# A change to a kernel

A Trainium2 kernel in raw Bass. Each change is traced through the code before it is run; then its result is given, and at the end why.

## The inputs

From the reference program:

~~~python
D_MODEL = 2048
BATCH = 1
SEQ = 256
DEPTH = 1
CTX_LEN = 256
GRID_W = 64
EPS = 1e-6
N_MOD = 6
CONV_DIM = 2048
CONV_WIDTH = 31
DN_HEADS = 16
DN_DK = 128
DN_DV = 128
DN_QK = DN_HEADS * DN_DK
DN_V = DN_HEADS * DN_DV
SHORT_CONV = 5
CHUNK = 64
PEER_HEADS = 8
PEER_KEYS = 128
PEER_EXPERTS = PEER_KEYS * PEER_KEYS
PEER_QDIM = 256
PEER_HALF = PEER_QDIM // 2
PEER_TOPK = 16
PEER_BLOCK = 128
COL_GLU = 2 * CONV_DIM
COL_QKV = 2 * DN_QK + DN_V
COL_Z = DN_V
COL_AB = 4 * DN_HEADS
COL_BR = 2 * D_MODEL
IN_COLS = COL_GLU + COL_QKV + COL_Z + COL_AB + COL_BR
BRANCH_WIDTH = 1024
N_BRANCH = 3
A_HEADS = 8
A_KEY = 128
A_VAL = BRANCH_WIDTH // A_HEADS
A_FDIM = A_HEADS * A_KEY
A_CHUNK = 64
B_HEADS = 8
B_HDIM = BRANCH_WIDTH // B_HEADS
B_CONV = 4
B_C = 8.0
C_HDIM = 64
C_HEADS = BRANCH_WIDTH // C_HDIM
C_GROUPS = 2
C_STATE = 128
C_CONV = 4
C_CHUNK = 128
C_CONV_DIM = BRANCH_WIDTH + 2 * C_GROUPS * C_STATE
IN_COLS_2 = sum(SPLITS)
_first_inputs = second_inputs
def setup_inputs(seed=0):
    out = dict(first_inputs(seed))
    for name, value in second_inputs(seed + 1).items():
        if name != "x":
            out[name + "_2"] = value
    return out
def setup_inputs(seed=0):
    import zlib
    import numpy as np
    out = dict(_drawn_inputs(seed))
    spreads = {}
    factors = {'conv_b': 3.73,
     'conv_ln_g': 2.973,
     'conv_ln_b': 5.666,
     'dn_norm_g': 3.004,
     'ssd_d_2': 28.961}
    for name, (base, spread) in spreads.items():
        noise = np.random.default_rng([zlib.crc32(name.encode()), seed]).standard_normal(out[name].shape)
        drawn = base * np.exp(spread * noise) if base else spread * noise
        out[name] = jnp.asarray(drawn.astype(out[name].dtype))
    for name, factor in factors.items():
        out[name] = (out[name] * factor).astype(out[name].dtype)
    return out
~~~

## The kernel

This version passes the check below. Parts that the changes do not touch are left out, as marked.

~~~python
import concourse.bass as bass
from concourse import mybir
from contextlib import ExitStack, contextmanager
P = 128
D = 2048
KT = D // P
L = 256
EPS = 1e-6
SLOTS = 4
HEADS = 16
SHORT = 5
WIDTH = 31
# ... lines 13 to 33 left out
class ModRows:
# ... lines 35 to 37 left out
        self.k, self.first, self.pieces, self.sums, self.bank = k, first, pieces, sums, bank
# ... lines 39 to 49 left out
        k, c, kt = self.k, m // KT, m % KT
# ... lines 51 to 62 left out
    def columns(self, pe, c):
        pe.wait_ge(self.stepped, KT * (c + 1))
        for m in range(4):
            mm = pe.matmul(self.bank[:, 4 * c + m:4 * c + m + 1], self.total(c)[:, m * P:(m + 1) * P],
                           self.k.ones[:, 0:1], start=True, stop=True)
# ... lines 68 to 73 left out
class Core:
    def __init__(self, nc, ctx, inputs):
        self.nc, self.i = nc, inputs
        sb = lambda name, shape: ctx.enter_context(nc.sbuf_tensor(name, shape, F32))
        sem = lambda name: ctx.enter_context(nc.semaphore(name))
        at = -(-nc.sbuf_base // 32) * 32
# ... lines 80 to 85 left out
        self.ident, self.ones = self.cst[:, 0:P], self.cst[:, P:2 * P]
# ... lines 87 to 92 left out
        self.ps = [ctx.enter_context(nc.psum_tensor(f"bank{b}", [P, 512], F32)) for b in range(8)]
# ... lines 94 to 98 left out
        self.tile_done, self.tile_out = sem("tile_done"), sem("tile_out")
# ... lines 100 to 115 left out
    def sem(self, stage, name):
        self.stage_sems[stage].append(self.nc.alloc_semaphore(name))
        return self.stage_sems[stage][-1]
# ... lines 119 to 132 left out
    def part(self):
        if self.group is not None:
            yield self.group
        else:
            with ExitStack() as stage:
                yield stage, self.opened(stage)
    def t(self, slot, n):
        return self.arena[:, slot:slot + n, :]
    def r(self, slot, n):
        return self.rounded[slot // 8][:, slot % 8:slot % 8 + n, :]
    def halves(self, slot, part, n):
        return self.r(slot, 2 * n).rearrange("p (s m) c -> p s m c", m=2)[:, :, part, :]
# ... lines 145 to 163 left out
    def both_tokens(self, part, kt):
        return flat(self.r(self.quad(kt) + 2 * part, 2))
    def x_part(self, part, kt):
        return self.r(self.quad(kt) + 2 * part, 1)[:, 0, :]
    def kept_x_part(self, part, kt):
        slot = 32 + 4 * kt if kt < 8 else 33 + 4 * (kt - 8)
        return self.r(slot + 2 * part, 1)[:, 0, :]
    def key_tile(self, h):
        return self.t(80, 32)[:, bass.ds(h * 2, 2), :].rearrange("p s c -> p (s c)")
    def value_tile(self, h):
        return self.t(112, 32)[:, bass.ds(h * 2, 2), :].rearrange("p s c -> p (s c)")
    def query_tile(self, h):
        return self.t(160, 16)[:, bass.ds(h, 1), :].rearrange("p s c -> p (s c)")
def half_high(k, act, g, r, q, s):
    act.wait_ge(k.half_loaded[2 * (r % 2) + q], g * 32 + (16 * ((s + r - k.halves_from) // 2) + 16))
    act.activation(k.half(0, r, q), k.raw_half(r, q), ACT.Copy).then_inc(k.hi_done, 1)
# ... lines 180 to 191 left out
def first_stage(k, w, following, side_sync):
# ... lines 193 to 196 left out
    QUARTERS = 4
    ON_PE = (NCH - 2) * QUARTERS
    ON_DVE = 2 * QUARTERS
    RING = 6
    tiles = 32
    halves = 2 * tiles
# ... lines 203 to 214 left out
    partial = lambda m, c: flat(k.t(182 + 4 * m + 2 * c, 2))
    rstd = k.rstd[:, 0:2 * L]
    both = k.silu_c[:].rearrange("p (b t) -> p t b", b=2)
    tokens = lambda t: k.x_ctx(slice(0, 2 * L))[:, t, :]
    tile = lambda slot, j: k.t(slot + j, 1)[:, 0, :]
    b0 = COL_AT["b_mod"][0]
    with k.part() as (stage, block):
        sem = lambda n: k.sem(stage, f"first_{n}")
        cols_in, silu_done, step, kept, turned, own_step, own_read, mods, gains = (sem(n) for n in (
# ... lines 224 to 229 left out
        carried, opened = sem("glu_carried"), sem("gates_open")
# ... lines 231 to 236 left out
        def _(sp):
# ... lines 238 to 242 left out
            def own(n):
                if n >= 2:
                    sp.wait_ge(own_step, 8 * (n - 1))
# ... lines 246 to 277 left out
        def _(pe):
            def turn(first, last):
                pe.wait_ge(kept, last)
                for n in range(first, last):
                    for m in range(4):
                        c = 8 * CHUNK[n] + 2 * m
                        mm = pe.transpose(k.ps[7][:, c:c + 2], rows_of(n)[:, m * P:(m + 1) * P], k.ident[0:2, 0:2])
                mm.then_inc(turned, 1)
            def glu_half(i):
                j, q = i // 2, i % 2
                tile_, kq = part_of(i)
                if kq == 0 and tile_ >= 4:
                    pe.wait_ge(glu_out, tile_ - 3)
                pe.wait_ge(k.hi_done, 2 * (s + j) + q + 1)
                both_, one_ = k.ps[tile_ % 4][:], k.ps[tile_ % 4][:, 0:L]
                part = lambda p, m: k.staged(p, q)[:, m * P:(m + 1) * P]
                for m in range(8):
# ... lines 295 to 297 left out
                    pe.matmul(both_, part(0, m), k.halves(k.quad(kt), 0, 2), start=(kt == 0), stop=False, skip_group_check=True)
                pe.wait_ge(k.lo_done, 2 * (s + j) + q + 1)
                for m in range(8):
                    kt = 8 * kq + m
                    mm = pe.matmul(one_, part(1, m), k.x_part(0, kt), start=False, stop=(kt == KT - 1), skip_group_check=True)
# ... lines 303 to 305 left out
            for n in range(ON_PE):
# ... lines 307 to 314 left out
                mm.then_inc(step, 1)
                if n == 17:
                    turn(0, 4)
                if n in (20, 21):
                    glu_half(n - 20)
                if n == 7:
                    pe.wait_ge(added, KT - 1)
                    pe.matmul(k.ps[1][:, 0:2 * L], k.ones[:], squares, start=True, stop=True).then_inc(summed, 1)
            pe.wait_ge(own_step, 8 * ON_DVE)
            for m in range(2):
                for c in range(2):
                    for b in range(4):
                        at = 8 * m + 4 * c + b
                        mm = pe.matmul(k.ps[7][:, 64 + at:65 + at], partial(m, c)[:, b * P:(b + 1) * P], k.ones[:, 0:1],
                                       start=True, stop=True)
            mm.then_inc(own_read, 1)
            turn(4, 6)
            for i in range(2, halves):
                glu_half(i)
                for c in range(4):
                    if i == ROW_AT[KT * c + KT - 1] + 2:
                        gate1.columns(pe, c)
        @block.scalar
        def _(act):
            def keep(c):
                act.wait_ge(step, QUARTERS * (c + 1))
                act.copy(rows_of(c), k.ps[4 + c % 2][0:2, 0:CH]).then_inc(kept, 1)
            def high(j, q):
# ... lines 343 to 346 left out
                act.activation(k.staged(0, q), k.raw(j % 2)[:, q * 1024:(q + 1) * 1024], ACT.Copy).then_inc(k.hi_done, 1)
# ... lines 348 to 350 left out
            def context_high(t):
                act.wait_ge(c_done, t + 1)
                act.activation(k.r(k.quad(t) + 1, 1)[:, 0, :], tile(CONTEXT, t), ACT.Copy).then_inc(c_high, 1)
            def carry(j):
# ... lines 355 to 360 left out
                act.copy(dst, k.ps[j % 4][:, L:2 * L]).then_inc(carried, 1)
            def open_gates(q):
                act.wait_ge(glu_out, 4 * q + 4)
                x = k.t(GATE + 4 * q, 4)
                act.activation(x, x, ACT.Sigmoid).then_inc(opened, 1)
# ... lines 366 to 394 left out
            for i in range(4, halves + 1):
# ... lines 396 to 406 left out
        def _(dve):
            def own(n):
                c, q = n // QUARTERS, n % QUARTERS
                dve.wait_ge(own_in[n % 2], 16 * (n // 2 + 1))
                for j in range(4):
                    kt = 4 * q + j
                    for m in range(2):
                        rows, g = own_piece(n)[:, j * CH:(j + 1) * CH], k.silu_c[:, KT * m + kt:KT * m + kt + 1]
                        if kt == 0:
                            ins = dve.tensor_scalar(partial(m, c), rows, g, None, ALU.mult)
                        else:
                            dve.wait_ge(own_step, 8 * n + 2 * j + m - 1)
                            ins = dve.scalar_tensor_tensor(out=partial(m, c), in0=rows, scalar=g, in1=partial(m, c),
                                                           op0=ALU.mult, op1=ALU.add)
                        ins.then_inc(own_step, 1)
# ... lines 422 to 445 left out
            def join(j):
                dve.wait_ge(carried, j + 1)
                dst = tile(GATE, j) if j < KT else tile(VALUE, j % 4)
                dve.tensor_tensor(dst, k.ps[j % 4][:, 0:L], dst, ALU.add).then_inc(glu_out, 1)
# ... lines 450 to 490 left out
            dve.wait_ge(own_read, 1)
            dve.tensor_tensor(k.mod_x[:, 8:16], columns[:, 8:16, 0], k.cols[:, b0 + 8:b0 + 16], ALU.add).then_inc(mods, 1)
            dve.tensor_tensor(k.mod_x[:, 24:32], k.ps[7][:, 64:72], k.cols[:, b0 + 24:b0 + 32], ALU.add).then_inc(mods, 1)
            dve.wait_ge(mods, 4)
            dve.scalar_tensor_tensor(out=k.gain1[:, 8:16], in0=k.mod_x[:, 24:32], scalar=1.0, in1=k.col("norm1_g")[:, 8:16],
                                     op0=ALU.add, op1=ALU.mult).then_inc(gains, 1)
            dve.wait_ge(gains, 2)
            both_halves(1)
            dve.tensor_tensor(k.mod_c[:, 0:24], columns[:, :, 1], k.cols[:, b0:b0 + 24], ALU.add).then_inc(mods, 1)
            dve.tensor_tensor(k.mod_c[:, 24:32], k.ps[7][:, 72:80], k.cols[:, b0 + 24:b0 + 32], ALU.add).then_inc(mods, 1)
            dve.wait_ge(mods, 6)
            dve.scalar_tensor_tensor(out=k.gain1[:, 16:32], in0=k.mod_c[:, 16:32], scalar=1.0, in1=k.col("norm1_g"),
                                     op0=ALU.add, op1=ALU.mult).then_inc(gains, 1)
            for i in range(4, halves):
                low(i // 2, i % 2)
                if out_at(i) is not None:
                    join(out_at(i))
# ... lines 508 to 515 left out
            join(31)
# ... lines 517 to 519 left out
def kv_stage(k, w, following):
    nc = k.nc
    s, e0 = k.raws, k.evacs
    tiles = w.shape[0]
    halves = 2 * tiles
# ... lines 525 to 532 left out
    pair_end = lambda g: next(i for i in range(halves) if conv_by(i) >= 2 * TAPS * (g + 1))
    chunk_end = lambda c: next(i for i in range(halves) if row_by(i) >= KT * (c + 1))
# ... lines 535 to 540 left out
    with k.part() as (stage, block):
        sem = lambda n: k.sem(stage, f"kv_{n}")
# ... lines 543 to 548 left out
        def _(sp):
# ... lines 550 to 553 left out
            for j in range(2, tiles):
                sp.wait_ge(k.lo_done, 2 * (s + j - 2) + 2)
                sp.dma_start(k.raw(j % 2), w[j]).then_inc(k.raw_loaded[j % 2], 16)
                for n in range(2, 16):
                    at = next(i for i in range(halves) if row_by(i) >= 4 * (n - 1))
# ... lines 559 to 562 left out
        def _(pe):
# ... lines 564 to 572 left out
            for i in range(halves):
                j, q = i // 2, i % 2
                if q == 0 and j >= 4:
                    pe.wait_ge(k.tile_out, e0 + j - 3)
# ... lines 577 to 596 left out
        def _(act):
            def high(j, q):
# ... lines 599 to 601 left out
                act.activation(k.staged(0, q), k.raw(j % 2)[:, q * 1024:(q + 1) * 1024], ACT.Copy).then_inc(k.hi_done, 1)
            def evacuate(j):
# ... lines 604 to 607 left out
                act.copy(flat(k.t(80 + 2 * j, 2)), k.ps[j % 4][:]).then_inc(k.tile_out, 1)
# ... lines 609 to 616 left out
            def keep(g):
                act.wait_ge(conv_step, 2 * TAPS * (g + 1))
                act.copy(flat(k.t(64 + 2 * g, 2)), sums(g)[:]).then_inc(conv_kept, 1)
# ... lines 620 to 622 left out
            for i in range(halves + 1):
                if i > 0:
                    high(i // 2, i % 2)
                if i == 0:
                    first_taps(1)
                    act.wait_ge(wab_in, 16)
                    act.activation(wab_high, wab, ACT.Copy).then_inc(wab_hi, 1)
# ... lines 630 to 639 left out
        def _(dve):
# ... lines 641 to 658 left out
            for i in range(halves + 1):
# ... lines 660 to 664 left out
                if i == halves:
# ... lines 666 to 672 left out
                if i == halves - 1:
# ... lines 674 to 679 left out
def short_conv(k, dve, step, freed, pairs, tmp):
    taps = [SHORT // 2] + [q for q in range(SHORT) if q != SHORT // 2]
    bufs = len(tmp)
    for p, pair in enumerate(pairs):
        for n, q in enumerate(taps):
            for b, (slot, width, w0, j) in enumerate(pair):
                m = 10 * p + 2 * n + b
                x = k.t(slot + width * j, width)
# ... lines 688 to 706 left out
def query_stage(k, w, w_next):
    nc = k.nc
    s, e0 = k.raws, k.evacs
    tiles = w.shape[0]
    halves = 2 * tiles
# ... lines 712 to 716 left out
    with k.part() as (stage, block):
        sem = lambda n: k.sem(stage, f"query_{n}")
# ... lines 719 to 732 left out
        def _(pe):
            for i in range(halves):
                j, q = i // 2, i % 2
                if q == 0:
                    pe.wait_ge(k.tile_out, e0 + j - 3)
# ... lines 738 to 740 left out
                x_of = k.x_part if j == 0 else k.kept_x_part
# ... lines 742 to 752 left out
                if i < 4:
# ... lines 754 to 756 left out
                    for t in range(4 * i, 4 * i + 4):
                        mm = pe.matmul(k.ps[4][:, 0:L], k.ones[:], conv_out(t), start=(t == 0), stop=(t == KT - 1))
                    if i == 3:
                        mm.then_inc(summed, 1)
                if 8 <= i < 8 + KT:
                    t = i - 8
                    pe.wait_ge(squared, t + 1)
                    pe.matmul(k.ps[5][:, 0:L], k.ones[:], square(t), start=(t == 0), stop=(t == KT - 1)).then_inc(added, 1)
        @block.scalar
        def _(act):
            def high(j, q):
# ... lines 768 to 770 left out
                act.activation(k.staged(0, q), k.raw(j % 2)[:, q * 1024:(q + 1) * 1024], ACT.Copy).then_inc(k.hi_done, 1)
            def evacuate(j):
# ... lines 773 to 775 left out
                act.copy(k.t(160 + j, 1)[:, 0, :], k.ps[j % 4][:, 0:L]).then_inc(k.tile_out, 1)
# ... lines 777 to 780 left out
            def move(u):
                act.activation(k.halves(32 + 8 * u, 1, 4), k.halves(160 + 8 * u, 0, 4), ACT.Copy).then_inc(moved, 1)
# ... lines 783 to 788 left out
            for i in range(halves):
# ... lines 790 to 820 left out
        def _(dve):
# ... lines 822 to 827 left out
            for i in range(halves):
# ... lines 829 to 854 left out
def conv_stage(k, w, following3, scratch):
# ... lines 856 to 871 left out
    with k.part() as (stage, block):
        sem = lambda n: k.sem(stage, f"conv_{n}")
# ... lines 874 to 952 left out
        def _(pe):
# ... lines 954 to 965 left out
            def gate_sums():
# ... lines 967 to 972 left out
                for c in range(4):
                    mm = pe.matmul(k.ps[6][:, P + 32 * c:P + 32 * c + 32], k.ones[:], k.gb[:, c, 0:32], start=True, stop=True)
# ... lines 975 to 978 left out
            for j in range(tiles):
# ... lines 980 to 982 left out
                else:
                    pe.wait_ge(k.tile_out, queries_out + j - 3)
# ... lines 985 to 1002 left out
        def _(act):
            def evacuate(j):
                act.wait_ge(tile_ready, j + 1)
                act.copy(k.t(64 + j, 1)[:, 0, :], k.ps[j % 4][:, 0:L]).then_inc(tile_kept, 1)
            def keep(n):
                p, b = n // 2, n % 2
                slot, width, _w0, j = pairs[p][b]
                act.wait_ge(step, 10 * p + 9 + b)
                act.activation(k.t(slot + width * j, width), k.t(tmp[n % 4], width), ACT.Silu).then_inc(kept, 1)
# ... lines 1012 to 1059 left out
            act.copy(rows, k.ps[5][:, 256:256 + P]).then_inc(rows_kept, 1)
# ... lines 1061 to 1148 left out
        at = slice(32 * b, 32 * b + 32)
# ... lines 1150 to 1164 left out
def delta_prepare(k, w, slot_of, following3, scratch):
    nc = k.nc
    s, e0 = k.raws, k.evacs
    tiles = w.shape[0]
    four_d = lambda slot: flat(k.t(slot, 4)).rearrange("p (d c t) -> p d c t", c=4, d=2)
# ... lines 1170 to 1179 left out
    first_plain, first_turned = (k.t(slot, 1).rearrange("p s (d c t) -> p (s d) c t", d=2, t=32)
                                 for slot in (FIRST_PLAIN, FIRST_TURNED))
    key = lambda h: flat(k.t(80 + 2 * h, 2)).rearrange("p (c t) -> p c t", t=P)
    query = lambda h: flat(k.t(160 + h, 1)).rearrange("p (c t) -> p c t", t=P)
    gsum4 = k.gsum.rearrange("p (c d h) -> p c d h", c=CHUNKS, d=2)
    percol = lambda ap, h, c, d: ap[:, 32 * c + 16 * d + h:32 * c + 16 * d + h + 1]
    lnbeta = lambda h, c, d: k.gb[:, c, 32 + 16 * d + h:33 + 16 * d + h]
    EARLY = 8
    base = lambda h: 2 + 3 * h if h < EARLY else 28 + 4 * (h - EARLY)
    at_half = lambda i, off: [h for h in range(HEADS) if base(h) + off == i]
    halves = 2 * tiles
    with k.part() as (stage, block):
        sem = lambda n: k.sem(stage, f"prep_{n}")
        sem2 = lambda n: [sem(f"{n}{b}") for b in range(2)]
        mask_in, diff_done, relu_done, e_done, eg_done, kk_ready, n_done, attn_done, qg_done, masked, zeroed = (
            sem(n) for n in ("mask_in", "diff_done", "relu_done", "decay_done", "row_exp_done", "kk_ready",
                             "matrix_done", "attn_done", "qg_done", "attn_masked", "blocks_zeroed"))
        grow_in, m_out, aq_out, blk_in = (sem2(n) for n in ("rows_in", "matrix_out", "attn_out", "blocks_in"))
        sub_step, sub_done = sem2("sub_step"), sem2("sub_done")
        late_zeroed = sem("late_zeroed")
        first_in, first_set = sem("first_head_in"), sem("first_head_set")
        @block.sync
        def _(sp):
            sp.wait_ge(k.rows_out, 16 * 8)
            def rows_in(h):
                if h >= 2:
                    sp.wait_ge(eg_done, h - 1)
# ... lines 1207 to 1271 left out
        def _(pe):
# ... lines 1273 to 1282 left out
            for i in range(halves):
                j, q = i // 2, i % 2
                if q == 0 and j >= 4:
                    pe.wait_ge(k.tile_out, e0 + j - 3)
                pe.wait_ge(k.hi_done, 2 * (s + j) + q + 1)
                part = lambda p, m: k.staged(p, q)[:, m * P:(m + 1) * P]
                out = k.ps[j % 4][:, 0:L]
                for m in range(8):
                    kt = 8 * q + m
                    pe.matmul(out, part(0, m), k.kept_x_part(0, kt), start=(kt == 0), stop=False)
                    pe.matmul(out, part(0, m), k.kept_x_part(1, kt), start=False, stop=False)
                pe.wait_ge(k.lo_done, 2 * (s + j) + q + 1)
                for m in range(8):
                    kt = 8 * q + m
                    mm = pe.matmul(out, part(1, m), k.kept_x_part(0, kt), start=False, stop=(kt == KT - 1))
                mm.then_inc(k.half_done, 1)
                for h in at_half(i, 2):
                    products(h)
        @block.scalar
        def _(act):
            def high(j, q):
                if q == 0:
                    act.wait_ge(k.raw_loaded[j % 2], 16 * ((s + j) // 2) + 16)
                act.wait_ge(k.half_done, 2 * (s + j) + q - 1)
                act.activation(k.staged(0, q), k.raw(j % 2)[:, q * 1024:(q + 1) * 1024], ACT.Copy).then_inc(k.hi_done, 1)
            def evacuate(j):
                act.wait_ge(k.half_done, 2 * (s + j + 1))
                if j == 0:
                    act.wait_ge(k.spilled, 80)
                if j == 24:
                    act.wait_ge(k.last_spilled, 16)
                if j == 32:
                    for b in range(2):
                        act.wait_ge(m_out[b], 16 * HEADS // 2)
                        act.wait_ge(aq_out[b], 16 * HEADS // 2)
                act.activation(k.t(slot_of(j), 1)[:, 0, :], k.ps[j % 4][:, 0:L],
                               ACT.Sigmoid if j >= 32 else ACT.Copy).then_inc(k.tile_out, 1)
            def gates(q):
                act.wait_ge(k.tile_out, e0 + 4 * q + 4)
                x = k.t(slot_of(4 * q), 4)
                act.activation(x, x, ACT.Sigmoid if q < 4 else ACT.Silu)
            def row_exp(h):
                act.wait_ge(grow_in[h % 2], 16 * (h // 2 + 1))
                if h == 0:
                    act.wait_ge(k.spilled, 80)
# ... lines 1328 to 1350 left out
            for i in range(halves):
# ... lines 1352 to 1421 left out
            from_diagonal(pool, d6, first_plain, PLAIN6, first_set)
            from_diagonal(pool, r6, first_turned, TURNED6, first_set)
        @block.vector
        def _(dve):
            def low(j, q):
                dve.wait_ge(k.hi_done, 2 * (s + j) + q + 1)
                dve.tensor_tensor(k.staged(1, q), k.raw(j % 2)[:, q * 1024:(q + 1) * 1024], k.staged(0, q),
                                  ALU.subtract).then_inc(k.lo_done, 1)
            def differences(h):
                dve.wait_ge(grow_in[h % 2], 16 * (h // 2 + 1))
                if h >= 2:
                    dve.wait_ge(attn_done, h - 1)
                for d in range(2):
                    ins = dve.tensor_tensor(e[h % 2][:, d], gsum4[:, :, d, h:h + 1].broadcast_to([P, CHUNKS, P]),
                                            grow[h % 2][:, d], ALU.subtract)
                ins.then_inc(diff_done, 1)
# ... lines 1438 to 1477 left out
                    dve.tensor_copy(turned[0].rearrange("p (i j) -> p i j", j=32),
                                    v.rearrange("p i j -> p j i")).then_inc(sub_done[0], 1)
                    yield
            sub = substitute()
            left = [60]
            for i in range(halves):
                low(i // 2, i % 2)
                room = 3
                for h in at_half(i, 0):
                    if h < EARLY:
                        differences(h)
                for h in at_half(i, 4):
                    matrices(h)
                    room = 0
# ... lines 1492 to 1506 left out
def delta_scan(k, y_slot, gate_slot, z_slot, hi_slot, lo_slot, scratch):
    nc = k.nc
    four = lambda ap: ap.rearrange("p (c t) -> p c t", t=P)
    both = lambda ap: ap.rearrange("p (d c t) -> p d c t", d=2, t=P)
    flat4 = lambda ap: ap.rearrange("p c t -> p (c t)")
    at = lambda slot, n: flat(k.t(slot, n))
# ... lines 1513 to 1528 left out
    bank = lambda b: four(k.ps[b][:])
    S, O = (0, 1), (2, 3)
# ... lines 1531 to 1544 left out
    with k.part() as (stage, block):
        sem = lambda n: k.sem(stage, f"dn_{n}")
# ... lines 1547 to 1627 left out
        def _(pe):
# ... lines 1629 to 1721 left out
            def norm_sums(h):
# ... lines 1723 to 1727 left out
                pe.matmul(sums(h), k.ones[:], square, start=True, stop=True).then_inc(summed, 1)
# ... lines 1729 to 1772 left out
        def _(act):
            def vnew(h, s):
                for d in range(2):
                    act.wait_ge(new_ready[d], 4 * h + s + 1)
                    act.copy(vn[d], bank(S[d])[:, 1, :]).then_inc(vn_done[d], 1)
            def values(n):
# ... lines 1779 to 1782 left out
                act.copy(vtok[n % 2], ahead(n, T1)).then_inc(vtok_done, 1)
            def x5_out(n):
# ... lines 1785 to 1787 left out
                act.copy(x5, ahead(n, X5)).then_inc(x5_kept, 1)
            def x6_out(n):
# ... lines 1790 to 1792 left out
                act.copy(x6, ahead(n, X6)).then_inc(x6_kept, 1)
            def z5_out(n):
# ... lines 1795 to 1799 left out
                for b in (0, 2):
                    act.copy(invt[n % 2][quarter(b), 0, :, quarter(b + 1)], z[quarter(b), :, quarter(b + 1)])
                act.copy(r6[quarter(2), :, quarter(3)], z[quarter(2), :, quarter(3)]).then_inc(z5_kept[0], 1)
            def z6_out(n):
                act.wait_ge(z6_ready, n + 1)
                act.copy(invt[n % 2][LOW, 0, :, HIGH], ahead(n, Z6)[LOW, :, HIGH]).then_inc(z6_kept[0], 1)
# ... lines 1806 to 1815 left out
            def high(h):
                act.wait_ge(normed, h + 1)
                act.activation(k.r(hi_slot + h, 1)[:, 0, :], o(h), ACT.Copy).then_inc(o_high, 1)
# ... lines 1819 to 1823 left out
            def weight_high(q):
                act.wait_ge(k.raw_loaded[k.raws % 2], 16 * (k.raws // 2) + 16)
                act.activation(k.staged(0, q), k.raw(0)[:, q * 1024:(q + 1) * 1024], ACT.Copy).then_inc(k.hi_done, 1)
# ... lines 1827 to 1958 left out
def output_stage(k, weights, o_hi, o_lo, br_slot, y_slot, x_slot, following3, x_saved):
    nc = k.nc
    s, e0 = k.raws, k.evacs
    tiles = 48
    halves = 2 * tiles
    w = lambda j: weights[j // 16][j % 16]
    tile = lambda slot, j: k.t(slot + j, 1)[:, 0, :]
# ... lines 1966 to 1968 left out
    with k.part() as (stage, block):
        sem = lambda n: k.sem(stage, f"outs_{n}")
# ... lines 1971 to 1975 left out
        carried = sem("carried")
# ... lines 1977 to 2003 left out
        def _(pe):
            def sums(m):
                pe.wait_ge(squared, m + 1)
                for tt in range(2):
                    mm = pe.matmul(k.ps[4 + tt][:, 0:1], tile(SQ, m % 4)[:, tt * P:(tt + 1) * P], k.ones[:, 0:1],
# ... lines 2009 to 2016 left out
            for i in range(halves):
# ... lines 2018 to 2022 left out
                if q == 0 and j >= 4:
                    pe.wait_ge(k.tile_out, e0 + j - 3)
# ... lines 2025 to 2030 left out
                for m in range(8):
# ... lines 2032 to 2038 left out
                    if j >= 32:
                        pe.matmul(k.ps[j % 4][:], part(0, m), flat(k.r(T + 2 * kt, 2)), start=(kt == 0), stop=False,
                                  skip_group_check=True)
# ... lines 2042 to 2045 left out
                for m in range(8):
                    kt = 8 * q + m
                    mm = pe.matmul(out, part(1, m), hi(kt), start=False, stop=(kt == KT - 1), skip_group_check=(j >= 32))
# ... lines 2049 to 2055 left out
        def _(act):
            def high(j, q):
# ... lines 2058 to 2060 left out
                act.activation(k.staged(0, q), k.raw(j % 2)[:, q * 1024:(q + 1) * 1024], ACT.Copy).then_inc(k.hi_done, 1)
            def merged_high(m):
                act.wait_ge(merged, m + 1)
                act.activation(k.r(M_HI + m, 1), k.t(M_LO + m, 1), ACT.Copy).then_inc(m_high, 1)
# ... lines 2065 to 2071 left out
            def carry(m):
                act.wait_ge(k.half_done, 2 * (s + 32 + m + 1))
                act.copy(tile(Q, m), k.ps[m % 4][:, L:2 * L]).then_inc(carried, 1)
            act.activation(root15, k.ps[4][:, 0:L], ACT.Sqrt, bias=k.eps[:, 0:1], scale=1.0 / P).then_inc(rooted15, 1)
            act.wait_ge(normed15, 1)
            act.activation(k.r(o_hi + 15, 1)[:, 0, :], o15, ACT.Copy).then_inc(high15, 1)
            for i in range(halves):
# ... lines 2079 to 2103 left out
        def _(dve):
# ... lines 2105 to 2108 left out
            def merge(m):
                dve.wait_ge(k.half_done, 2 * (s + m + 1))
                dve.tensor_tensor(tile(br_slot, m), k.ps[m % 4][:, 0:L], tile(br_slot, m), ALU.mult).then_inc(k.tile_out, 1)
                dve.wait_ge(k.tile_out, e0 + m + 1)
# ... lines 2113 to 2116 left out
            def residual(m):
# ... lines 2118 to 2122 left out
                dve.nop().then_inc(k.tile_out, 1)
            def join(m):
                dve.wait_ge(carried, m + 1)
                dve.tensor_tensor(tile(Q, m), k.ps[m % 4][:, 0:L], tile(Q, m), ALU.add).then_inc(k.tile_out, 1)
# ... lines 2127 to 2133 left out
            for i in range(halves):
# ... lines 2135 to 2160 left out
                if i >= 67 and i % 2:
                    join((i - 67) // 2)
            join(15)
# ... lines 2164 to 2167 left out
def expert_input(k, u, pair_slot, q_slot, key_slot, score_slot, w_slot, acts_dram, v):
    nc = k.nc
    s, e0 = k.raws, k.evacs
# ... lines 2171 to 2174 left out
    row = lambda slot: k.t(slot, 1)[:, 0, :]
# ... lines 2176 to 2185 left out
    with k.part() as (stage, block):
        sem = lambda n: k.sem(stage, f"peer_{n}")
# ... lines 2188 to 2190 left out
        carried, activated = sem("carried"), sem("activated")
# ... lines 2192 to 2225 left out
        def _(pe):
# ... lines 2227 to 2238 left out
            def half(t0, g, r, q, first):
                if q == 0 and not first:
                    pe.wait_ge(k.tile_out, g * SLOTS + (e0 + t0 + r - 3))
                part = lambda p, m: k.half(p, r, q)[:, m * P:(m + 1) * P]
                pe.wait_ge(k.hi_done, g * (2 * SLOTS) + (2 * (s + t0 + r) + q + 1))
                for m in range(8):
                    kt = 8 * q + m
                    pe.matmul(k.ps[r][:], part(0, m), flat(k.r(pair_slot + 2 * kt, 2)), start=(kt == 0), stop=False,
                              skip_group_check=True)
                pe.wait_ge(k.lo_done, g * (2 * SLOTS) + (2 * (s + t0 + r) + q + 1))
                for m in range(8):
                    kt = 8 * q + m
                    mm = pe.matmul(k.ps[r][:, 0:L], part(1, m), k.r(pair_slot + 2 * kt, 1)[:, 0, :], start=False,
                                   stop=(kt == KT - 1), skip_group_check=True)
# ... lines 2253 to 2292 left out
        def _(act):
            def high(t0, g, r, q):
                half_high(k, act, g, r, q, s + t0)
            def carry(t0, g, r, buffer, first=False):
# ... lines 2297 to 2299 left out
                act.copy(buffer(r), k.ps[r % 4][:, L:2 * L]).then_inc(carried, 1)
            def activate(t0, g, r, buffer):
                act.wait_ge(k.tile_out, g * SLOTS + (e0 + t0 + r + 1))
                act.activation(buffer(r), buffer(r), ACT.Gelu_apprx_tanh).then_inc(activated, 1)
            def scores_kept(first):
                for b in range(first, first + 4):
                    act.wait_ge(scored, b + 1)
                    act.copy(scores[:, b * 512:(b + 1) * 512], k.ps[4 + b % 4][:]).then_inc(copied, 1)
            def keep(g, r):
                act.wait_ge(hots_read, g * (2 * SLOTS) + (2 * r + 2))
                at = bass.ds(g * SLOTS * 4 + 4 * r, 4)
                act.copy(weights[:, :, at].rearrange("p n t -> p t n"),
# ... lines 2312 to 2354 left out
            for m, dst in enumerate((i1t, i2t, wt)):
                act.wait_ge(turned, m + 1)
                act.copy(dst, k.ps[4 + m][:, 0:L]).then_inc(columns, 1)
# ... lines 2358 to 2369 left out
            act.activation(act_part(0, 0), row(192), ACT.Copy).then_inc(k.a_high, 1)
# ... lines 2371 to 2374 left out
        def _(dve):
            def low(t0, g, r, q):
                half_low(k, dve, g, r, q, s + t0)
            def join(t0, g, r, buffer):
                dve.wait_ge(carried, g * SLOTS + (t0 + r + 1))
                dve.tensor_tensor(buffer(r), k.ps[r % 4][:, 0:L], buffer(r), ALU.add).then_inc(k.tile_out, 1)
            count = [0]
            def choose(n):
                cand, eq, small = (row(slot) for slot in work[n % 2])
# ... lines 2384 to 2447 left out
            for i in range(2 * CHOOSE):
                low(0, 0, i // 2, i % 2)
                if i % 2 and i > 1:
                    join(0, 0, i // 2 - 1, early)
# ... lines 2452 to 2468 left out
            join(CHOOSE - 4, 0, 3, early)
            low(CHOOSE, 0, 1, 0)
            low(CHOOSE, 0, 1, 1)
            join(CHOOSE, 0, 0, early)
# ... lines 2473 to 2478 left out
            for r in (2, 3):
                for q in range(2):
                    low(CHOOSE, 0, r, q)
                join(CHOOSE, 0, r - 1, early)
# ... lines 2483 to 2492 left out
            def placing(g, first):
                for r in range(SLOTS):
                    for q in range(2):
                        low(60, g, r, q)
                        if q == 1 and r > 0:
                            join(60, g, r - 1, late)
                        elif q == 1:
                            join(56, g, 3, early if first else late)
# ... lines 2501 to 2504 left out
            for r in range(SLOTS):
                for q in range(2):
                    low(LAST, 0, r, q)
                join(LAST - 4, 0, r + 3, late)
# ... lines 2509 to 2515 left out
            join(LAST, 0, 3, late)
    k.raws += tiles
    k.evacs += tiles
def expert_output(k, v, act_slot, acts_dram, x_slot, gate, x_saved, following3, sum_slot, scaled_slot):
# ... lines 2520 to 2527 left out
    part = lambda m, r: k.r(196 + m + 2 * (r % 2), 1)[:, 0, :]
    weighted, a_high, a_low = k.weighted, k.a_high, k.a_low
    with k.part() as (stage, block):
# ... lines 2531 to 2533 left out
        cols_set, squared, square_read, scaled_done = (k.sem(stage, f"expert_{n}") for n in (
            "norm_cols", "squared", "square_read", "scaled"))
# ... lines 2536 to 2538 left out
        both, ones_gains = k.norm_cols[:, 0:16], k.norm_cols[:, 16:48].rearrange("p (m c) -> p m c", c=2)
# ... lines 2540 to 2587 left out
        def _(pe):
            def group(g, first, last):
                for r in range(SLOTS):
                    pe.wait_ge(a_low, g * SLOTS + (r + 1))
                    for q in range(2):
                        if first and r == 0:
                            pe.wait_ge(k.tile_out, outs - 2 + 2 * q)
# ... lines 2595 to 2621 left out
            for m in range(KT):
                mm = pe.matmul(k.ps[5][:, m:m + 1], row_sums[m // 8][:, (m % 8) * P:(m % 8 + 1) * P], k.ones[:, 0:1],
# ... lines 2624 to 2640 left out
        def _(act):
            def group(g, first):
                for r in range(SLOTS):
# ... lines 2644 to 2651 left out
                    act.activation(part(0, r), acts(r), ACT.Copy).then_inc(a_high, 1)
# ... lines 2653 to 2658 left out
            for b in range(4):
                act.copy(ytok(0)[:, 512 * b:512 * b + 512], k.ps[b][:]).then_inc(kept, 1)
# ... lines 2661 to 2725 left out
def dt_product(k, h_slot):
    H = 16
    with k.part() as (stage, block):
# ... lines 2729 to 2741 left out
        def _(act):
            act.wait_ge(dt_ready, 1)
            act.copy(k.dt_raw[0:H, :], k.ps[0][0:H, 0:L]).then_inc(kept, 1)
# ... lines 2745 to 2749 left out
def mixers(k, w, following3, sum_slot, pair_slot, plain_slot, x_saved):
    nc = k.nc
    s, e0 = k.raws, k.evacs
    experts_read = 2 * s
    tiles = w.shape[0]
    halves = 2 * tiles
    H, G, SH, W = 8, 2, 16, 4
    wide = lambda slot, c: flat(k.t(slot + 4 * c, 4))
    tile = lambda slot, j: k.t(slot + j, 1)[:, 0, :]
# ... lines 2759 to 2800 left out
    with k.part() as (stage, block):
        sem = lambda n: k.sem(stage, f"mix_{n}")
# ... lines 2803 to 2822 left out
        carried = sem("carried")
        k.x_out, k.split_low, k.gate_done = x_out, split_low, gate_done
        def have(eng, j):
            eng.wait_ge(k.tile_out, e0 + j + 1)
# ... lines 2827 to 2855 left out
        def _(pe):
# ... lines 2857 to 2862 left out
            def cum():
# ... lines 2864 to 2866 left out
                pe.matmul(k.ps[7][:, SH:2 * SH], k.ones, datok[:, 0, :], start=True, stop=False)
# ... lines 2868 to 2939 left out
            def rows(h):
# ... lines 2941 to 2947 left out
                pe.matmul(b[:, P:L], d[0], k.ones, start=True, stop=False)
                pe.matmul(b[:, P:L], d[1], incl, start=False, stop=True).then_inc(row_ready, 1)
            def y(h):
# ... lines 2951 to 2955 left out
                pe.matmul(out[:, 0:L], pair(0), lm[h % 2][:, 0:L], start=True, stop=False, skip_group_check=True)
                pe.matmul(out[:, P:L], pair(1), lm[h % 2][:, L:384], start=False, stop=True,
                          skip_group_check=True).then_inc(y_ready, 1)
            def h_sums(c):
# ... lines 2960 to 2963 left out
                for h in range(4 * c, 4 * c + 4):
                    pe.wait_ge(hsquared, h + 1)
                    mm = pe.matmul(k.ps[4 + h // 2][:, L * (h % 2):L * (h % 2) + L], k.ones[:], hsq(h), start=True, stop=True)
                    if h % 2:
                        mm.then_inc(hsummed, 1)
            def c_sums():
                pe.wait_ge(hroot, 2)
                for g in range(G):
                    for m in range(4):
                        pe.wait_ge(csquared, 4 * g + m + 1)
                        mm = pe.matmul(k.ps[4 + g][:, 0:L], k.ones[:], csq(4 * g + m), start=(m == 0), stop=(m == 3))
# ... lines 2975 to 2992 left out
            for i in range(halves):
                j, half = i // 2, i % 2
                if half == 0 and j >= 4:
                    pe.wait_ge(k.tile_out, e0 + j - 3)
# ... lines 2997 to 2999 left out
                for m in range(8):
# ... lines 3001 to 3003 left out
                    pe.matmul(both, part(0, m), hi_lo(kt), start=(kt == 0), stop=False, skip_group_check=True)
                pe.wait_ge(k.lo_done, 2 * (s + j) + half + 1)
                for m in range(8):
                    kt = 8 * half + m
                    mm = pe.matmul(one_, part(1, m), hi(kt), start=False, stop=(kt == KT - 1), skip_group_check=True)
# ... lines 3009 to 3046 left out
        def _(act):
            def high(j, half):
                half_high(k, act, 0, j, half, s)
            def carry(j):
# ... lines 3051 to 3053 left out
                act.copy(place(j), k.ps[j % 4][:, L:2 * L]).then_inc(carried, 1)
# ... lines 3055 to 3081 left out
            def sigmoids(p, b):
# ... lines 3083 to 3086 left out
                for m, (dst, bias) in enumerate(((rs, "ba"), (igs, "bx"))):
                    act.activation(tile(dst, h), k.ps[4 + 2 * (p % 2) + b][:, m * L:(m + 1) * L], ACT.Sigmoid,
# ... lines 3089 to 3100 left out
            def v_kept(first):
                for b in range(first, first + 2):
                    act.wait_ge(turned, b + 1)
                    act.copy(flat(k.t(64 + 2 * b, 2)), k.ps[4 + b][:]).then_inc(vtok_done, 1)
# ... lines 3105 to 3107 left out
            def off_kept():
                for b in range(2):
                    act.wait_ge(off_ready, b + 1)
                    act.copy(flat(k.t(148 + 2 * b, 2)), k.ps[4 + b][:]).then_inc(off_done, 1)
            def o_kept(first):
                for h in range(first, first + 4):
                    act.wait_ge(o_ready, h + 1)
                    act.copy(oa(h), k.ps[4 + h % 4][:, 0:L]).then_inc(o_done, 1)
# ... lines 3116 to 3143 left out
            def high_part(b, c, done, need):
                act.wait_ge(done, need)
                act.activation(k.r(OUT_HI[b] + 4 * c, 4), k.t(OUT_LO[b] + 4 * c, 4), ACT.Copy).then_inc(split_high, 1)
            def gate_act(n):
                have(act, BEFORE_GATES + 4 * n + 3)
                x = k.t(GATE_AT[n // 4] + 4 * (n % 4), 4)
                act.activation(x, x, ACT.Sigmoid).then_inc(gate_done, 1)
# ... lines 3151 to 3155 left out
            for c in range(4):
                act.wait_ge(scaled, c + 1)
                act.activation(k.halves(pair_slot + 8 * c, 0, 4), k.t(plain_slot + 4 * c, 4), ACT.Copy).then_inc(h_high, 1)
            act.wait_ge(wdt_in, 16)
            act.activation(wdt_hi, wdt, ACT.Copy).then_inc(wdt_high, 1)
            for i in range(halves):
# ... lines 3162 to 3220 left out
        def _(dve):
# ... lines 3222 to 3295 left out
            def level(l, c, step):
                w_ = 1 << l
                left = lambda slot: halved(wide(slot, c), w_)[:, :, 0, :]
                right = lambda slot: halved(wide(slot, c), w_)[:, :, 1, :]
# ... lines 3300 to 3389 left out
            def h_lower(c):
                dve.wait_ge(h_high, c + 1)
                dve.tensor_tensor(k.halves(pair_slot + 8 * c, 1, 4), k.t(plain_slot + 4 * c, 4),
                                  k.halves(pair_slot + 8 * c, 0, 4), ALU.subtract).then_inc(h_low, 1)
            def join(j):
                dve.wait_ge(carried, j + 1)
                dve.tensor_tensor(place(j), k.ps[j % 4][:, 0:L], place(j), ALU.add).then_inc(k.tile_out, 1)
# ... lines 3397 to 3420 left out
            for i in range(halves):
                if i >= 2:
                    low(i // 2, i % 2)
                if i % 2 and i > 1:
                    join(i // 2 - 1)
# ... lines 3426 to 3508 left out
            join(tiles - 1)
    k.raws += tiles
    k.evacs += tiles
def branch_outputs(k, w, x_slot, x_saved, gain, out):
# ... lines 3513 to 3515 left out
    halves = 2 * tiles
    tile = lambda slot, j: k.t(slot + j, 1)[:, 0, :]
# ... lines 3518 to 3521 left out
    with k.part() as (stage, block):
        sem = lambda n: k.sem(stage, f"final_{n}")
# ... lines 3524 to 3538 left out
        def _(pe):
            def sums(m):
                pe.wait_ge(squared, m + 1)
                for tt in range(2):
                    mm = pe.matmul(k.ps[4 + tt][:, 0:1], tile(SQ, m % 4)[:, tt * P:(tt + 1) * P], k.ones[:, 0:1],
# ... lines 3544 to 3546 left out
            for i in range(halves):
# ... lines 3548 to 3551 left out
                else:
                    pe.wait_ge(k.tile_out, outs + i - 3)
# ... lines 3554 to 3574 left out
        def _(act):
# ... lines 3576 to 3585 left out
            for i in range(halves):
                high(i // 2, i % 2)
                if i == 12:
                    act.wait_ge(k.tile_out, outs)
                    x4 = k.t(GATE_AT[2] + 12, 4)
                    act.activation(x4, x4, ACT.Sigmoid).then_inc(last_gates, 1)
# ... lines 3592 to 3603 left out
        def _(dve):
# ... lines 3605 to 3619 left out
            for i in range(halves + 2):
                if i < halves:
# ... lines 3622 to 3640 left out
def program(nc, inputs, out):
    with ExitStack() as ctx:
        k = Core(nc, ctx, inputs)
        i = inputs
        def one(slot, count):
            return lambda j: k.t(slot, count)[:, bass.ds(j, 1), :].rearrange("p s c -> p (s c)")
        def fixed(slot):
            return lambda kt: k.t(slot + kt, 1)[:, 0, :]
        def rounded(slot):
            return lambda kt: k.r(slot + kt, 1)[:, 0, :]
# ... lines 3651 to 3656 left out
        def keep(slot, count, func=ACT.Copy):
            def evac(act, j, ps):
                return act.activation(one(slot, count)(j), ps, func)
# ... lines 3660 to 3681 left out
def _weights(w, kt=KT):
# ... lines 3683 to 3767 left out
~~~

## The check

Each version is built for the chip and then run in the instruction-level simulator with its race detector on. The run must end, and the outputs must be finite and agree with the reference within bounds. A version can fail by a data race, a semaphore race, a deadlock, NaN or inf, wrong values, a read of memory that it has not written, or a refusal by the build. The simulator fills memory that was never written with NaN and refuses most reads of bytes that still belong to an earlier tile. The race detector takes semaphore waits and drains, with what follows from them, as order. Queue order serves between TensorE's matmuls and transposes, except in the row-tile case below; on another engine it does not order a compute instruction's write after an earlier compute instruction's read, whatever the distance. It also counts as data races, when nothing orders them, two engines on one PSUM bank and 32-partition quadrant, reads included; two matmuls from different row tiles of one tiling mode into one bank and quadrant; and two Pool instructions in which different Q7 cores both read or both write the same 16 partitions, the cores being counted from each operand's start partition. A wait on an engine's compute instruction covers its earlier compute instructions. Most reads of SBUF or PSUM bytes last written under another tensor's name are refused, padding included.

## Change 1, to the kernel above

~~~diff
--- before.py
+++ after.py
@@ -283,6 +283,14 @@
                         c = 8 * CHUNK[n] + 2 * m
                         mm = pe.transpose(k.ps[7][:, c:c + 2], rows_of(n)[:, m * P:(m + 1) * P], k.ident[0:2, 0:2])
                 mm.then_inc(turned, 1)
+            def own_sums(m):
+                pe.wait_ge(own_step, 8 * ON_DVE)
+                for c in range(2):
+                    for b in range(4):
+                        at = 8 * m + 4 * c + b
+                        mm = pe.matmul(k.ps[7][:, 64 + at:65 + at], partial(m, c)[:, b * P:(b + 1) * P], k.ones[:, 0:1],
+                                       start=True, stop=True)
+                mm.then_inc(own_read, 1)
             def glu_half(i):
                 j, q = i // 2, i % 2
                 tile_, kq = part_of(i)
@@ -320,15 +328,9 @@
                 if n == 7:
                     pe.wait_ge(added, KT - 1)
                     pe.matmul(k.ps[1][:, 0:2 * L], k.ones[:], squares, start=True, stop=True).then_inc(summed, 1)
-            pe.wait_ge(own_step, 8 * ON_DVE)
-            for m in range(2):
-                for c in range(2):
-                    for b in range(4):
-                        at = 8 * m + 4 * c + b
-                        mm = pe.matmul(k.ps[7][:, 64 + at:65 + at], partial(m, c)[:, b * P:(b + 1) * P], k.ones[:, 0:1],
-                                       start=True, stop=True)
-            mm.then_inc(own_read, 1)
+            own_sums(0)
             turn(4, 6)
+            own_sums(1)
             for i in range(2, halves):
                 glu_half(i)
                 for c in range(4):
@@ -496,6 +498,7 @@
                                      op0=ALU.add, op1=ALU.mult).then_inc(gains, 1)
             dve.wait_ge(gains, 2)
             both_halves(1)
+            dve.wait_ge(own_read, 2)
             dve.tensor_tensor(k.mod_c[:, 0:24], columns[:, :, 1], k.cols[:, b0:b0 + 24], ALU.add).then_inc(mods, 1)
             dve.tensor_tensor(k.mod_c[:, 24:32], k.ps[7][:, 72:80], k.cols[:, b0 + 24:b0 + 32], ALU.add).then_inc(mods, 1)
             dve.wait_ge(mods, 6)
~~~

### Trace

1. The diff, hunk by hunk.
 - Hunk 1 (PE, `first_stage`): new helper `own_sums(m)`. It waits `own_step`, runs eight matmuls into `k.ps[7]` columns 64+8m to 71+8m, and increments `own_read` once.
 - Hunk 2 (PE): the block of sixteen matmuls with one increment becomes `own_sums(0)`, `turn(4, 6)`, `own_sums(1)`. The second set now comes after the transposes.
 - Hunk 3 (DVE): `dve.wait_ge(own_read, 2)` is added before the `k.mod_c` reads of bank 7. The earlier `dve.wait_ge(own_read, 1)` stays.

2. Indices. For m=0, `at` runs 0..7 over c=0,1 and b=0..3, so columns 64..71. For m=1, `at` runs 8..15, so columns 72..79. The same sixteen columns are written as before, from the same `partial(m, c)` slices of 128 columns. Each matmul has `start=True, stop=True`, so nothing accumulates and clearing the bank's bits loses no data. The Trainium skill's PSUM page says that the clear touches bits, not data. Legality and values are unchanged.

3. Counts. `own_read` goes to 1 after `own_sums(0)` and to 2 after `own_sums(1)`, both from PE, whose matmuls complete in program order. The waits are 1, then 2. The wait `own_step >= 8 * ON_DVE` is 8*8 = 64: `own(n)` for n=0..7 makes 4*2 = 8 increments each, giving 64. The second call finds it already met. No semaphore ambiguity arises from these lines.

4. Does anything deadlock? `own_sums(1)` needs only `own_step`, which `own_sums(0)` already required, and the PE's arrival past `turn(4, 6)`. That turn waits `kept` 6, coming from ACT, exactly as before. DVE's new wait of 2 needs only PE to pass these points, before `glu_half(2)`. No cycle appears in the printed lines.

5. DVE's reads after the first wait:
 `dve.wait_ge(own_read, 1)`
 `dve.tensor_tensor(k.mod_x[:, 8:16], columns[:, 8:16, 0], ...)`
 `dve.tensor_tensor(k.mod_x[:, 24:32], k.ps[7][:, 64:72], ...)`
 The second plainly reads bank 7 on all partitions. Its data comes from `own_sums(0)`, so the value is ready at count 1. The definition of `columns` is left out, but its result does not matter for this read.

6. Which PE work may overlap that read? After the increment to 1, PE runs `turn(4, 6)` and then `own_sums(1)`, both writing `k.ps[7]`. In the earlier version the sixteen sums were all complete at count 1, leaving only `turn(4, 6)` to be ordered. A wait on `turned` among the left-out DVE lines 450 to 490 could order that turn; it is not printed. Even granting it, `turned` is incremented on the last transpose of `turn(4, 6)`, before `own_sums(1)` issues, and so says nothing about the new matmuls.

7. Does PE wait for DVE before `own_sums(1)`? Its only wait is `own_step >= 64`. That covers DVE instructions through the last `own` step, while the read at columns 64..71 waits on `own_read`, which itself exists only after `own_step` reached 64. So the read is later than anything PE waited for. PE is not held back.

8. Could DVE be held until `own_sums(1)` finished by another path, such as `low` through `hi_done` and `half_done`? The printed `for i in range(4, halves)` lows come after these reads. Halves 0 and 1 ran on PE at n=20 and 21, before the sums, so their `half_done` gives no order. Only a wait on halves from 2 onward would, and none is printed before the read. The new wait for 2 stands after `both_halves(1)`, too late for both `k.mod_x` reads.

9. Are disjoint columns enough? No. Columns 64..71 and 72..79 lie in one 2 KiB bank, and the matmul outputs cover all four quadrants. The Trainium skill's PSUM page gives the rule by bank and quadrant, with a VectorE read against a TensorE write raising `PSUM_COLLISION` even at different addresses. The check counts the pair as a data race.

10. The remaining place: `k.mod_c[:, 24:32]` reads columns 72..79 after `own_read` 2, so its producer is ordered. The later `glu_half` writes use banks 0..3 through `tile_ % 4`. That part closes.

11. Forecast: values and counts are sound, but DVE's `k.mod_x[:, 24:32]` read of bank 7 is unordered with the matmuls of `own_sums(1)` into that bank. The fault does not depend on timing for a detector that works from waits. A data race is expected first; the only reservation is an unseen wait in the left-out DVE lines.

Verdict before the run: it fails with a data race (chance of passing: 5 in 100).

### Result

The version failed with a data race.

~~~text
PsumBankConflict: PSUM bank conflict (core 0): DVE READ(bank7) and the earlier PE WRITE(bank7) both use PSUM bank 7, partitions 0-31, and nothing orders them: the earlier instruction is PE instruction #169 and engine DVE is only synchronized with PE instructions through #161.
Prior Instruction I-456 :  PE Matmult out=[dt.float32@bank7_set+79:[[512, 128], [1, 1]]] in=[dt.float32@cst_set+128:[[256, 128], [1, 1]], dt.float32@arena_set+48512:[[51200, 128], [1, 128]]] start_tensor_calc=True stop_tensor_calc=True tile_size=(128, 128) tile_position=(0, 0)  update:S[first_mod_own_summed]++1
Current Instruction I-2274 : DVE TensorTensor wait:S[first_mod_own_summed]>=1 out=[dt.float32@mod_x_set+8:[[96, 128], [1, 8]]] in=[dt.float32@bank7_set+16:[[512, 128], [2, 8]], dt.float32@cols_set+72:[[409, 128], [1, 8]]] op=AluOpType.add  update:S[first_mods]++1
~~~

## Trying a fix

Steps 6 to 9 found it. PE #169, writing `bank7_set+79`, is the last matmul of `own_sums(1)`. The reported DVE read, `columns[:, 8:16, 0]` at `bank7_set+16`, precedes step 9's read under the same wait of 1. Both `k.mod_x` reads need `own_read` 2 first.

~~~diff
--- before.py
+++ after.py
@@ -491,5 +491,5 @@
             low(1, 1)
             dve.wait_ge(turned, 2)
-            dve.wait_ge(own_read, 1)
+            dve.wait_ge(own_read, 2)
             dve.tensor_tensor(k.mod_x[:, 8:16], columns[:, 8:16, 0], k.cols[:, b0 + 8:b0 + 16], ALU.add).then_inc(mods, 1)
             dve.tensor_tensor(k.mod_x[:, 24:32], k.ps[7][:, 64:72], k.cols[:, b0 + 24:b0 + 32], ALU.add).then_inc(mods, 1)
~~~

At `own_read` 2 all of `own_sums(1)` has completed, so both `k.mod_x` reads follow #169; the later wait of 2 is already met. PE reaches that count needing only `kept` 6 and `own_step` 64, and DVE was already synchronized through #161, likely the end of `turn(4, 6)`, so no cycle appears. The split and the order on PE stay. The remaining risk is a left-out bank 7 access, which the first fault may have hidden. Chance of passing: 94 in 100.

The patched version passed the check.

The run confirms that a wait for 2 orders both `k.mod_x` reads behind `own_sums(1)`; the patched version was not run on a chip. This cures the fault and gives up those reads beside `own_sums(1)`, with the DVE work behind them up to the later wait. The cause's "need `own_read` 2 first" is too strong: PE could wait for the reads before `own_sums(1)`. The later wait for 2 is now redundant, and no printed wait uses the count of 1 any more, so the split no longer lets any printed read start early. The context line `dve.wait_ge(turned, 2)` in the patch bears out that #161 ends `turn(4, 6)`: the eight matmuls of `own_sums(1)` are then #162 to #169.

## Why change 1 failed

The check states the deciding rule: two engines on one PSUM bank and quadrant need order, whatever the columns. The Trainium skill's PSUM page agrees. A chip is harmed whenever the write and the read overlap in time. Before the change, the single `own_read` increment followed all sixteen sums, so a wait for 1 covered every one of them.

The trace in hindsight. Step 6 decided it, with steps 8 and 9: count 1 no longer covers the second eight matmuls, and the wait for 2 stood too late.

Step 11 names the `k.mod_x[:, 24:32]` read; the message names the one before it, `k.mod_x[:, 8:16]`. Step 5 set aside the definition of `columns` as left out, though `turn` writes `k.ps[7]`. The later read had the same gap and was not run separately.

The reservation about left-out DVE lines is settled for the reported read: no unseen wait orders it after `own_sums(1)`. Step 6's granted wait on `turned` is real: the patch prints it as `dve.wait_ge(turned, 2)`, and it orders `turn(4, 6)` but not `own_sums(1)`. The patched version passed, so the check found no second fault behind the first.

To carry over. When a block of PSUM writes is split so that its semaphore counts higher, check every existing wait on the old count against the later writes to the same bank and quadrants, including reads of other columns.
